# A change to a kernel

A Trainium2 kernel in Tile. Each change is traced through the code before it is run; then its result is given, and at the end why.

## The inputs

From the reference program:

~~~python
D_MODEL = 1024
BATCH = 1
SEQ = 128
DEPTH = 1
DEC_BATCH = 1
DEC_SEQ = 1024
PAST_LEN = 128
GRID_W = 64
HEAD_DIM = 64
N_HEADS = 4
ATTN_W = N_HEADS * 2 * HEAD_DIM
LRU_W = D_MODEL // 4
LRU_BLOCKS = 4
LRU_BW = LRU_W // LRU_BLOCKS
CONV_W = 4
FOURIER_W = D_MODEL // 4
FOURIER_GROUPS = 4
FOURIER_GW = FOURIER_W // FOURIER_GROUPS
MIX_W = ATTN_W + LRU_W + FOURIER_W
IN_W = 3 * ATTN_W + 2 * LRU_W + FOURIER_W
FFN_HIDDEN = -(-8 * D_MODEL // (3 * 256)) * 256
ROPE_BASE = 10000.0
RG_C = 8.0
Q_BLOCK = 128
EPS = 1e-6
kernel_name = "hybrid_diff_lru_fourier_prefix_dit_step"
_drawn_inputs = setup_inputs
def setup_inputs(seed: int = 0) -> dict:
    key = jax.random.key(seed)
    ks = jax.random.split(key, 26)
    f32 = jnp.float32
    D = D_MODEL
    def nrm(k, shape, s=1.0):
        return jax.random.normal(k, shape, f32) * s
    a_c = jax.random.uniform(ks[23], (DEPTH, 2, LRU_W), f32, minval=0.9, maxval=0.999)
    s = a_c ** (1.0 / RG_C)
    lru_lambda = jnp.log(s) - jnp.log1p(-s)
    return {
        'x_prompt': nrm(ks[0], (BATCH, SEQ, D)),
        'x_sample': nrm(ks[1], (DEC_BATCH, DEC_SEQ, D)),
        'cache_k': nrm(ks[2], (DEC_BATCH, DEPTH, PAST_LEN, N_HEADS, 2, HEAD_DIM)),
        'cache_v': nrm(ks[3], (DEC_BATCH, DEPTH, PAST_LEN, N_HEADS, 2 * HEAD_DIM)),
        'state_lru': nrm(ks[4], (DEC_BATCH, DEPTH, 2, LRU_W), 0.5),
        'c': nrm(ks[5], (DEC_BATCH, D)),
        'c_ctx': nrm(ks[6], (D,)),
        'w_mod': nrm(ks[7], (DEPTH, D, 6 * D), 0.5 * D ** -0.5),
        'b_mod': nrm(ks[8], (DEPTH, 6 * D), 0.01),
        'g_pre_mix': 1.0 + nrm(ks[9], (DEPTH, D), 0.05),
        'g_post_mix': 1.0 + nrm(ks[10], (DEPTH, D), 0.05),
        'g_pre_ffn': 1.0 + nrm(ks[11], (DEPTH, D), 0.05),
        'g_post_ffn': 1.0 + nrm(ks[12], (DEPTH, D), 0.05),
        'w_in': nrm(ks[13], (DEPTH, D, IN_W), D ** -0.5),
        'w_out': nrm(ks[14], (DEPTH, MIX_W, D), MIX_W ** -0.5),
        'w_lambda': nrm(ks[15], (DEPTH, 4, HEAD_DIM), 0.1),
        'g_subln': 1.0 + nrm(ks[16], (DEPTH, 2 * HEAD_DIM), 0.05),
        'conv_w': nrm(ks[17], (DEPTH, CONV_W, LRU_W), CONV_W ** -0.5),
        'conv_b': nrm(ks[18], (DEPTH, LRU_W), 0.01),
        'lru_wa': nrm(ks[19], (DEPTH, 2, LRU_BLOCKS, LRU_BW, LRU_BW), LRU_BW ** -0.5),
        'lru_ba': nrm(ks[20], (DEPTH, 2, LRU_W), 0.01),
        'lru_wx': nrm(ks[21], (DEPTH, 2, LRU_BLOCKS, LRU_BW, LRU_BW), LRU_BW ** -0.5),
        'lru_bx': nrm(ks[22], (DEPTH, 2, LRU_W), 0.01),
        'lru_lambda': lru_lambda,
        'w_gate_up': nrm(ks[24], (DEPTH, D, 2 * FFN_HIDDEN), D ** -0.5),
        'w_down': nrm(ks[25], (DEPTH, FFN_HIDDEN, D), FFN_HIDDEN ** -0.5),
    }
def setup_inputs(seed=0):
    import zlib
    import numpy as np
    out = dict(_drawn_inputs(seed))
    spreads = {}
    factors = {'cache_k': 6.989,
     'cache_v': 5.817,
     'state_lru': 4.466,
     'g_post_mix': 3.618,
     'g_pre_ffn': 2.936,
     'g_post_ffn': 4.088,
     'w_lambda': 2.893,
     'g_subln': 6.435,
     'lru_ba': 46.308,
     'lru_bx': 8.0}
    for name, (base, spread) in spreads.items():
        noise = np.random.default_rng([zlib.crc32(name.encode()), seed]).standard_normal(out[name].shape)
        drawn = base * np.exp(spread * noise) if base else spread * noise
        out[name] = __import__('jax').numpy.asarray(drawn.astype(out[name].dtype))
    for name, factor in factors.items():
        out[name] = (out[name] * factor).astype(out[name].dtype)
    return out
~~~

## The kernel

This version passes the check below. Parts that the changes do not touch are left out, as marked.

~~~python
import math
from collections import deque
import numpy as np
import concourse.bass as bass
import concourse.tile as tile
from concourse import mybir
F32 = mybir.dt.float32
F32R = mybir.dt.float32r
AF = mybir.ActivationFunctionType
OP = mybir.AluOpType
AX = mybir.AxisListType
PSUM = bass.MemoryType.PSUM
P = 128
D = 1024
NL = 1024
NP = 128
T = NL + NP
NT = T // P
KT = D // P
CW = 384
# ... lines 21 to 26 stand in the diff
RG_C = 8.0
GAP = 3
TL = NL + GAP + NP
LCH = TL // 3
UNITS = [("xf", 0, 0), ("xf", 1, 0), ("k", 0, 0), ("k", 0, 1), ("k", 1, 0), ("k", 1, 1),
         ("q", 0, 0), ("q", 0, 1), ("xr", 0, 0), ("gr", 0, 0), ("xr", 1, 0), ("gr", 1, 0),
         ("q", 1, 0), ("q", 1, 1)]
_BASE = {"xr": 1536, "gr": 1792, "xf": 2048}
NU = len(UNITS)
_V = {}
# ... lines 37 to 43 left out
def _tables():
# ... lines 45 to 50 left out
    t["dft_l"] = dl.reshape(4, 2, P, 256).transpose(2, 0, 1, 3)
# ... lines 52 to 54 left out
    for b in range(2):
        s = slice(b * 64, b * 64 + 64)
# ... lines 57 to 69 left out
    ang = (rc[:, None, :] * inv[None, :, None]).astype(f32).reshape(32, NL)
# ... lines 71 to 74 left out
def _layout(inp):
# ... lines 76 to 79 left out
    cols = []
    for kind, u, p in UNITS:
        if kind in _BASE:
            cols.append(_BASE[kind] + u * P + r)
        else:
            cols.append((512 if kind == "k" else 0) + (4 * u + r % 4) * 64
                        + r // 64 * 32 + p * 16 + r // 4 % 16)
    w = a["w_in"][0]
    wu = w[:, np.concatenate(cols)].reshape(KT, P, 14, P).transpose(2, 1, 0, 3)
    o["w_in_u"] = wu.reshape(14, P, D)
# ... lines 90 to 97 stand in the diff
    o["w_mod1"] = wm[:, 2048:]
    col = lambda v: v.reshape(-1, P).T
    vec = [col(a["b_mod"][0]), col(a["g_pre_mix"][0]), col(a["g_post_mix"][0]),
           col(a["g_pre_ffn"][0]), col(a["g_post_ffn"][0]), col(a["g_subln"][0]),
           a["conv_w"][0].reshape(4, 2, P).transpose(2, 1, 0).reshape(P, 8),
           col(a["conv_b"][0]), col(a["lru_ba"][0]), col(a["lru_bx"][0]),
           col(a["lru_lambda"][0]), col(a["state_lru"][0, 0]),
           np.stack([a["c"][0].reshape(KT, P), a["c_ctx"].reshape(KT, P)], 2)
           .transpose(1, 0, 2).reshape(P, 16)]
    o["vec"] = np.concatenate(vec, 1)
    bd = np.zeros((P, 2, 2, 2, P), np.float32)
    for gi, n in enumerate(("lru_wa", "lru_wx")):
        for u in range(2):
            for b in range(2):
                s = slice(b * 64, b * 64 + 64)
                bd[s, :, gi, u, s] = a[n][0, :, 2 * u + b].transpose(1, 0, 2)
    o["lru_w"] = bd
    ck = a["cache_k"][0, 0].reshape(P, 8, 2, 2, 16).transpose(3, 2, 4, 1, 0).reshape(64, 8, P)
    o["cache_kt"] = np.concatenate([ck, ck], 0)
    o["cache_v"] = a["cache_v"][0, 0].reshape(P, 512)
    o["w_lambda"] = a["w_lambda"][0].reshape(1, 256)
# ... lines 119 to 132 left out
_OUTS = {"y": (T, D), "new_k": (P, 512), "new_v": (P, 512), "new_h": (2, 256)}
def _body(tc, nc, A):
    PE, ACT, DVE, POOL, SP = nc.tensor, nc.scalar, nc.vector, nc.gpsimd, nc.sync
    def pool(name, bufs=1, side="left", space=None, **kw):
        if space is not None:
            kw["space"] = space
        return tc.alloc_tile_pool(name=name, bufs=bufs, side=side, **kw)
    def rdma(eng, out, in_):
        f = lambda v: v.bitcast(F32) if v.dtype == F32R else v
        eng.dma_start(f(out), f(in_))
    def copy(eng, out, in_):
        if eng is ACT:
            ACT.activation(out, in_, AF.Copy)
        else:
            eng.tensor_copy(out, in_)
    def lo(out, x, hi, eng=DVE):
        eng.tensor_tensor(out, x, hi.bitcast(F32), op=OP.subtract)
    def rstd(out, ssq, n, eps_ap=None):
        POOL.tensor_scalar(out, ssq, 1.0 / n, EPS if eps_ap is None else eps_ap,
                           op0=OP.mult, op1=OP.add)
        POOL.tensor_tensor(out, out, mhalf[:, :out.shape[1]], op=OP.pow)
    def mm3(out, wh, wl, xh, xl, first, last):
        PE.matmul(out, wh, xl, start=first, stop=False)
        PE.matmul(out, wh, xh, start=False, stop=False)
        PE.matmul(out, wl, xh, start=False, stop=last)
    QH, QL, KH, KL = [tc.dram_tile([512, NL], F32, name=n) for n in ("QH", "QL", "KH", "KL")]
    VS = tc.dram_tile([T, 512], F32, name="VS")
    QHP, QLP, KHP, KLP = [tc.dram_tile([64, 8, P], F32, name=n) for n in ("QHP", "QLP", "KHP", "KLP")]
    MH = tc.dram_tile([D, T], F32, name="MH")
# ... lines 162 to 167 stand in the diff
    vec = cp.tile([P, NV], F32, name="vec")
    ident = cp.tile([P, P], F32, name="ident")
    mhalf = cp.tile([P, 16], F32, name="mhalf")
    M = cp.tile([P, 2, 48], F32, name="M")
    S1 = cp.tile([P, 2, KT], F32, name="S1")
    S2 = cp.tile([P, 2, KT], F32, name="S2")
    nlam = cp.tile([P, 1], F32, name="nlam")
    gsub = cp.tile([P, 1], F32, name="gsub")
    V = {k: vec[:, s:e] for k, (s, e) in _V.items()}
# ... lines 177 to 189 left out
    def load_x(t):
        n, i = divmod(t, 3)
        if i == 0:
            xch[n] = st.tile([P, 3, D], F32, name=f"x{n}", tag="x", bufs=4)
        xts[t] = xch[n][:, i]
        SP.dma_start(xts[t], A["x"][t * P:(t + 1) * P])
    def load_raw(i):
        raws[i] = wp.tile([P, D], F32, name=f"raw{i}", tag="raw", bufs=2)
        SP.dma_start(raws[i], A["w_in_u"][i])
# ... lines 199 to 201 left out
    def split_lo(i):
        r = raws.pop(i).rearrange("p (k c) -> p k c", c=P)
        lo(wsl[i][:, 1], r, wsl[i][:, 0])
    def split_hi(i):
        w = wsl[i] = wp.tile([P, 2, KT, P], F32R, name=f"w{i}", tag="w", bufs=4)
        copy(ACT, w[:, 0], raws[i].rearrange("p (k c) -> p k c", c=P))
    def mod_mm(bank, w, k):
        n = w.shape[1] // 4
        for j in range(4):
            PE.matmul(bank[32 * j:32 * j + 32, :n], cm[:, k], w[:, n * j:n * j + n],
                      start=(k == 0), stop=(k == KT - 1), tile_position=(0, 32 * j))
    def mod_rows(bank, pl, name, w):
        rows = pl.tile([P, 512], F32, name=f"rows{name}", tag="rows", bufs=1)
        copy(DVE, rows[:, :w], bank[:, :w])
        return rows
    def mod_cols(rows, name, c0, w, tag):
# ... lines 218 to 222 left out
        cs = slice(c0 // P, c0 // P + 4 * nb)
        bm = V["b_mod"][:, cs].rearrange("p (j b) -> p j b", b=nb)
        for r in range(2):
            DVE.tensor_tensor(M[:, r, cs].rearrange("p (j b) -> p j b", b=nb),
                              bv[:, :, :, r], bm, op=OP.add)
    SP.dma_start(vec, A["vec"])
    SP.dma_start(ident, A["ident"])
    POOL.memset(mhalf, -0.5)
    zero = st.tile([P, P], F32, name="zero")
    DVE.memset(zero, 0.0)
    POOL.memset(cm, 0.0)
    ACT.activation(cm[:, :, 0:2], V["cond"].rearrange("p (k r) -> p k r", r=2), AF.Silu)
    wm = {}
    def load_wm0(s, q):
        t = wm[s, q] = st.tile([P, 2, 2, 256], F32, name=f"wm{s}{q}", tag="wm", bufs=6)
        SP.dma_start(t.rearrange("p k g c -> p (k g c)"),
                     A["w_mod0"][s, :, D * q:D * (q + 1)])
    ssx = st.tile([P, NT], F32, name="ssx")
    rsx = st.tile([P, NT], F32, name="rsx")
    junk = hh[:, KT - 1, 0:D]
    def square_x(t):
        c = slice(t, t + 1)
        ACT.activation(junk, xts[t], AF.Square, accum_out=ssx[:, c])
        rstd(rsx[:, c], ssx[:, c], D)
    def norm_x(t):
        DVE.tensor_scalar(xts[t], xts[t], rsx[:, t:t + 1], None, op0=OP.mult)
    psu = [[s0.tile([P, 512], F32, name=f"pu{u}{n}") for n in range(NCH)] for u in range(2)]
    turned = {}
    def turn_x(n, k0, k1, u, m):
        b = turned[n, k0] = psu[u][m]
        for i in range(3):
            for k in range(k0, k1):
                PE.transpose(b[:, i * P:(i + 1) * P],
                             xts[3 * n + i][:, k * P:(k + 1) * P], ident)
    def take_x(n, k0, k1, eng):
        if n not in xT:
            xT[n] = st.tile([P, KT, CW], F32, name=f"xT{n}", tag="x", bufs=4)
        copy((DVE, ACT)[eng], xT[n][:, k0], turned[n, k0][:, :CW])
    us = {}
    def modulate(n, k):
        u = us[n, k] = st.tile([P, CW], F32, name=f"u{n}_{k}", tag="u", bufs=3)
        c0 = n * CW
        for a, b, r in ([(0, CW, 0)] if n < 2 else [(0, 256, 0), (256, CW, 1)]):
# ... lines 266 to 268 left out
            DVE.tensor_scalar(u[:, a:b], x, s, h, op0=OP.mult, op1=OP.add)
    def rest(n, k, eng):
        c = slice(n * CW, (n + 1) * CW)
        lo(hl[:, k, c], us.pop((n, k)), hh[:, k, c], (DVE, POOL)[eng])
    rows0 = {}
    def mod0_mm(s):
        bank = aux(f"mod0{s}", "a")
        for k in range(KT):
            w = wm.pop((s, k // 2)) if k % 2 else wm[s, k // 2]
            for j in range(4):
                PE.matmul(bank[32 * j:32 * j + 32, :P], cm[:, k],
# ... lines 280 to 282 left out
        copy(DVE, rows0[s], bank[:, :P])
    def mod0_cols(s):
        bt = aux(f"modt0{s}", "b")
        PE.transpose(bt[:, :P], rows0.pop(s), ident)
        ks = slice(2 * s, 2 * s + 2)
        v = lambda x: x.rearrange("p (g k) -> p g k", g=2)[:, :, ks]
        bv = bt[:, :P].rearrange("p (g j q) -> p g j q", g=2, j=2)
        for r in range(2):
            DVE.tensor_tensor(v(M[:, r, 0:16]), bv[:, :, :, r], v(V["b_mod"][:, 0:16]), op=OP.add)
            DVE.scalar_tensor_tensor(S1[:, r, ks], M[:, r, 8 + 2 * s:10 + 2 * s], 1.0,
                                     V["g_pre_mix"][:, ks], op0=OP.add, op1=OP.mult)
    def unit_step(n, k):
        for u in range(2):
            mm3(psu[u][n][:, :CW], wsl[u][:, 0, k], wsl[u][:, 1, k],
                hh[:, k, n * CW:(n + 1) * CW], hl[:, k, n * CW:(n + 1) * CW],
                k == 0, k == KT - 1)
    def warm(n):
        b = aux(f"warm{len(warmed)}", "b")
        warmed.append(b)
        for _ in range(n):
            PE.matmul(b[:, :P], zero, zero, start=True, stop=True)
    wl = st.tile([P, 4, 64], F32, name="wl")
    def load_lambda():
        src = A["w_lambda"]
        SP.dma_start(wl.rearrange("p a b -> p (a b)"),
                     bass.AP(tensor=src.tensor, offset=src.offset, ap=[[0, P], [1, 256]]))
    warmed = []
    issue = {"D": warm, "E": load_lambda, "X": load_x, "M": load_wm0, "L": load_raw, "Q": square_x, "N": norm_x, "T": turn_x,
             "C": take_x, "A": mod0_mm, "B": mod0_cols, "W": split_hi, "V": split_lo,
# ... lines 312 to 314 left out
    def mod_gen(mb):
        w = {}
        def load(i):
            s, k = divmod(i, KT)
            w[i] = mb.tile([P, D], F32, name=f"wmb{i}", tag="wmb", bufs=3)
            SP.dma_start(w[i], A["w_mod1"][k * P:(k + 1) * P, s * D:(s + 1) * D])
        for i in range(2):
            load(i)
        for _ in range(7):
            yield
        for s in range(4):
            bank = aux(f"modb{s}", "b")
            for k in range(KT):
# ... lines 328 to 330 left out
                mod_mm(bank, w.pop(i), k)
                yield
            rows = mod_rows(bank, mb, f"b{s}", 256)
            yield
            mod_cols(rows, f"b{s}", 2048 + s * D, 256, "b")
            yield
        for r in range(2):
            DVE.scalar_tensor_tensor(S2[:, r], M[:, r, 32:40], 1.0, V["g_pre_ffn"],
                                     op0=OP.add, op1=OP.mult)
        DVE.tensor_scalar(S2, S2, math.sqrt(D), None, op0=OP.mult)
        gt = mb.tile([P, 2, 2, KT], F32, name="gt")
        for g, (kk, n) in enumerate(((16, "g_post_mix"), (40, "g_post_ffn"))):
            for r in range(2):
                DVE.scalar_tensor_tensor(gt[:, g, r], M[:, r, kk:kk + 8], math.sqrt(D), V[n],
                                         op0=OP.mult, op1=OP.mult)
        yield
        bt = aux("gtt", "b")
        PE.transpose(bt[0:32, 0:P], gt.rearrange("p g r k -> p (g r k)"), ident)
        gs = mb.tile([32, P], F32, name="gs")
        copy(DVE, gs, bt[0:32, 0:P])
# ... lines 351 to 353 left out
    def store_mix(stage, k, src, parts=3, full=None):
        w = T // parts
        for q in range(parts):
            c = slice(q * w, (q + 1) * w)
            if full is None:
# ... lines 359 to 362 left out
            copy(ACT, mh, src[:, c])
            yield
            lo(ml, src[:, c], mh)
# ... lines 366 to 370 left out
    def fft_gen(f):
        ld = {}
        for n, shp in (("dft_g", [P, 2, P]), ("dft_p", [P, 2, P]), ("alt_row", [1, 256]),
                       ("alt_col", [P, 2]), ("dft_l", [P, 4, 2, 256])):
            ld[n] = f.tile(shp, F32, name=n)
            SP.dma_start(ld[n], A[n])
        dg, dp, dl = ld["dft_g"], ld["dft_p"], ld["dft_l"]
        for _ in range(5):
            yield
        g = f.tile([P, 4, 2, 256], F32, name="fg")
# ... lines 381 to 546 left out
    def rope_gen(f, isk, u, a, b):
# ... lines 548 to 562 left out
        for p_, (m, o, op) in enumerate(((a, b, OP.subtract), (b, a, OP.add))):
            for c0, c1 in ((0, HT), (HT, T)):
# ... lines 565 to 579 left out
                for (dst, dstp), t_ in ((dh, yh), (dl, yl)):
                    d4 = dst.rearrange("(u h q r) t -> u q r h t", u=2, h=4, q=2)[u, p_]
                    if e < w:
                        dp = dstp.rearrange("(q r) (u h) t -> u q r h t", u=2, q=2)[u, p_]
# ... lines 584 to 586 left out
    class Queue:
        def __init__(self, wait):
            self.wait, self.ready, self.items = wait, 0.0, deque()
        def step(self):
# ... lines 591 to 612 left out
    P_ = {}
    def evac(i, ps):
        kind, u, p = UNITS[i]
        src = ps[:, :, :CW]
        if kind == "xf":
            copy(DVE if u else ACT, xft[u].rearrange("p (n c) -> p n c", c=CW), src)
        elif kind == "xr":
            if u == 0:
# ... lines 621 to 625 left out
                rs = P_["res"] = pool("res", side="right")
# ... lines 627 to 662 left out
    DVE.tensor_reduce(dt, pr, axis=AX.X, op=OP.add)
    ACT.activation(dt, dt, AF.Exp)
    DVE.tensor_tensor(nlam, dt[:, 1:2], dt[:, 0:1], op=OP.subtract)
    DVE.tensor_scalar(nlam, nlam, LI, None, op0=OP.subtract)
# ... lines 667 to 683 left out
            r = wp.tile([P, 4, 256], F32, name=f"vr{half}{q}", tag="raw", bufs=2)
# ... lines 685 to 709 left out
        for half, src in ((0, KH), (1, KL)):
# ... lines 711 to 721 left out
        for half, (s0, s1) in ((0, (QH, QL)), (1, (QL, QH))):
# ... lines 723 to 739 left out
    def v_tile(half, t, b):
        cs = slice(256 * half, 256 * half + 256)
# ... lines 742 to 751 left out
                  wp.tile([P, D], F32, name=f"vs{t}", tag="raw", bufs=2)[:, :256])
# ... lines 753 to 773 left out
        for _ in range(n):
# ... lines 775 to 807 left out
        DVE.tensor_reduce(nm, s, axis=AX.XY, op=OP.max, negate=True)
# ... lines 809 to 831 left out
    def tgroup(n, g, eng, extra=None):
# ... lines 833 to 855 left out
    def osquare(n):
        d = U[n]
        o = d["o"]
        jk = aw.tile([P, P], F32, name=f"jk{n}", tag="jk", bufs=1)
        so = aw.tile([P, 1], F32, name=f"so{n}", tag="so", bufs=4)
        ACT.activation(jk, o, AF.Square, accum_out=so)
# ... lines 862 to 866 left out
        POOL.tensor_scalar(e0, s0, EPS, s0, op0=OP.mult, op1=OP.mult)
# ... lines 868 to 899 left out
        for k0, k1 in ks:
# ... lines 901 to 909 left out
        SP.dma_start(dst, bass.AP(tensor=s.tensor, offset=s.offset, ap=[[0, P], [1, D]]))
# ... lines 911 to 918 left out
    def rstd2(v):
        POOL.tensor_scalar(v[:, 0:1], v[:, 0:1], v[:, 1:2], D * EPS, op0=OP.add, op1=OP.add)
        POOL.tensor_tensor(v[:, 0:1], v[:, 0:1], mhalf[:, 0:1], op=OP.pow)
# ... lines 922 to 924 left out
            otm[t] = mo.tile([P, 2, 512], F32, name=f"tm{t}", tag="tm", bufs=2)
        ACT.activation(otm[t][:, n], opsum[t][n], AF.Square, accum_out=ovec[:, t, n:n + 1])
    def oproj_post1(t):
        o, tm, v = opsum.pop(t), otm[t], ovec[:, t]
# ... lines 929 to 936 left out
        (SP if t < NT - 1 else ACT).dma_start(X1[t * P:(t + 1) * P], xt[t])
        rstd2(v[:, 2:4])
    def oproj_post2(t):
        tm, v = otm[t], ovec[:, t]
        x = xt[t].rearrange("p (n c) -> p n c", c=512)
        for n in range(2):
            DVE.tensor_scalar(tm[:, n], x[:, n], v[:, 2:3], None, op0=OP.mult)
    opsum = {}
    def op_gen():
        for t in range(NT):
            opsum[t] = [op[t % 2].tile([P, 512], F32, name=f"op{t}{n}", tag=f"op{n}")
                        for n in range(2)]
            for ki, _ in enumerate(oproj_mm(t, opsum[t])):
# ... lines 950 to 956 left out
    def prompt_gen():
# ... lines 958 to 964 left out
        for half, ss in ((0, (KHP, QHP, QLP)), (1, (KLP, QLP, QHP))):
            for dst, src in zip((kp, *qp), ss):
                rdma(SP, g8(dst)[64 * half:64 * half + 64], src)
# ... lines 968 to 981 left out
        DVE.tensor_reduce(nm, s, axis=AX.X, op=OP.max, negate=True)
        e = big("ep", "p0")
        for i in range(2):
            yield
            for g in range(4 * i, 4 * i + 4):
                ACT.activation(g8(e)[:, g], s[:, g], AF.Exp, bias=nm[:, g:g + 1],
                               accum_out=ss[:, g:g + 1])
        s0, s1 = ss[:, 0:8:2], ss[:, 1:8:2]
        DVE.reciprocal(c, s1)
        DVE.scalar_tensor_tensor(c, c, nlam, s0, op0=OP.mult, op1=OP.mult)
        w, o = big("wtp", "wt"), big("op", "wt")
        hd = lambda x, h: x[:, h * P:(h + 1) * P]
        for h in range(NH):
            DVE.scalar_tensor_tensor(hd(w, h), g8(e)[:, 2 * h + 1], c[:, h:h + 1], g8(e)[:, 2 * h],
                                     op0=OP.mult, op1=OP.add)
        yield
        b = aux_free("tpp")
        for h in range(NH):
            PE.transpose(hd(b, h), hd(w, h), ident)
        copy(DVE, o[:, 512:1024], b)
        yield
        b = aux_free("opp")
        for h in range(NH):
            PE.matmul(hd(b, h), hd(o, 4 + h), hd(vp, h) if h < 2 else hd(vst[:, 7], h - 2),
                      start=True, stop=True)
        for h in range(NH):
            ACT.activation(o[:, 1024:], hd(b, h), AF.Square, accum_out=so[:, h:h + 1])
        DVE.scalar_tensor_tensor(c, s0, EPS, s0, op0=OP.mult, op1=OP.mult)
        DVE.scalar_tensor_tensor(so, so, 1.0 / P, c, op0=OP.mult, op1=OP.add)
        POOL.tensor_tensor(so, so, mhalf[:, :NH], op=OP.pow)
        yield
        for h in range(NH):
            DVE.tensor_scalar(hd(o, 4 + h), hd(b, h), so[:, h:h + 1], None, op0=OP.mult)
        yield
        b = aux_free("onp")
        for h in range(NH):
            PE.transpose(hd(b, h), hd(o, 4 + h), ident)
        for i in range(2):
# ... lines 1020 to 1023 left out
            DVE.scalar_tensor_tensor(ml, x, gsub, mh.bitcast(F32), op0=OP.mult, op1=OP.subtract)
# ... lines 1025 to 1030 left out
    def play(ops):
        for x in ops.split():
            if x[0] == "v":
                v_steps(int(x[1:]))
            elif x[0] == "p":
# ... lines 1036 to 1040 left out
    before, after_ = PRE.split("r")
# ... lines 1042 to 1048 left out
    for n in range(N + 7):
        a, t_, v, c = n, n - 3, n - 4, n - 6
        if n == LEAD:
# ... lines 1052 to 1056 left out
            woh = wo.tile([P, KT, D], F32R, name="woh")
            wol = wo.tile([P, KT, D], F32R, name="wol")
# ... lines 1059 to 1061 left out
            G1 = mx.tile([P, D], F32, name="G1")
            ovec = mx.tile([P, NT, 4], F32, name="ovec")
# ... lines 1064 to 1107 left out
        if has(n - 1):
            coef(n - 1)
            if not on_dve:
                weights(n - 1, POOL)
# ... lines 1112 to 1118 left out
        elif has(c):
# ... lines 1120 to 1139 left out
        if has(a) and units[a][1] == 6 and units[a][0] + 1 < NH:
            cache_lo(units[a][0] + 1)
    tp.release()
    al.release()
    aw.release()
    kv.release()
    PT, NS0, NS, HK, HK0, KO2, HQ = (5, 4), 4, 7, (7, 7), (2, 3), 5, 1
    CN = [64 * n for n in PT]
    CO = [0, CN[0]]
# ... lines 1149 to 1156 stand in the diff
    t2, t3 = [ring.tile([P, 512], F32, name=n) for n in ("t2", "t3")]
    slots = [ring.tile([P, 2, 512], F32R, name=f"gu{i}") for i in range(NS0)]
    mo = pool("mo", side="right")
    avp = pool("av", side="right", reuse_waits="tile")
    AV = [[avp.tile([P, 7, 4, CN[0]], F32R, name=f"av0{h}") for h in range(2)]]
    def load_gu(v):
        SP.dma_start(raw[v % 2].rearrange("p a c -> p (a c)"), A["w_gu"][VIS[v][0]])
    PRODS = (0, 3, 1, 4, 6, 2, 5)
    def weight_sums(v):
        r = raw[v % 2]
        POOL.tensor_tensor(t3, r[:, 1, 512:], r[:, 1, :512], op=OP.subtract)
        POOL.tensor_tensor(t2, t3, r[:, 0, :512], op=OP.add)
        POOL.tensor_tensor(r[:, 1, :512], r[:, 1, :512], r[:, 0, :512], op=OP.subtract)
    def prep(q):
        v, p = divmod(q, 7)
        if v >= NV_:
            return
        r = raw[v % 2]
        if q == 0:
            weight_sums(0)
        b11, b21, b12, b22 = r[:, 0, :512], r[:, 0, 512:], r[:, 1, :512], r[:, 1, 512:]
        src = (b11, t2, b21, t3, b12, b21, b22)[p]
        w = slots[q % NS]
        copy(ACT, w[:, 0], src)
        lo(w[:, 1], src, w[:, 0])
        if p == 2:
            POOL.tensor_tensor(b21, b21, t2, op=OP.subtract)
        elif p == 5 and v + 1 < NV_:
            weight_sums(v + 1)
        elif p == 6 and v + 2 < NV_:
            load_gu(v + 2)
    def token_split(dst, u, i, vs, src):
        c = slice(64 * i, 64 * i + 64)
        copy(ACT, dst[0][:, vs, :, c], src)
        lo(dst[1][:, vs, :, c], src, dst[0][:, vs, :, c])
    def token_operands1(dst, u, i):
        token_split(dst, u, i, slice(0, 2), u[:, 0:4:2])
        token_split(dst, u, i, slice(2, 3), u[:, 3:4])
    def token_sums(u):
        a11, a21, a12, a22 = [u[:, j] for j in range(4)]
        POOL.tensor_tensor(a22, a21, a22, op=OP.add)
        POOL.tensor_tensor(a21, a11, a21, op=OP.subtract)
        POOL.tensor_tensor(a11, a22, a11, op=OP.subtract)
        POOL.tensor_tensor(a12, a12, a11, op=OP.subtract)
    def token_operands2(dst, u, i):
        token_split(dst, u, i, slice(3, 7), u)
    hu, hb = {}, {}
    def h2_turn(t, q):
        tm = otm[t].rearrange("p n c -> p (n c)")
        hb[t, q] = b = dn.tile([P, 512], F32, name=f"ot{t}{q}", tag="dn")
        for i in range(4):
            k = 4 * q + i
            PE.transpose(b[:, i * P:(i + 1) * P], tm[:, k * P:(k + 1) * P], ident)
    def h2_mod(t, q):
        r = 0 if t < 8 else 1
        if q == 0:
            hu[t] = mo.tile([P, 4, 4, 64], F32, name=f"ou{t}", tag="ou", bufs=2)
        u, b = hu[t], hb.pop((t, q))
        for i in range(4):
# ... lines 1216 to 1220 left out
            else:
                DVE.tensor_scalar(o, x, S2[:, r, k:k + 1], M[:, r, 24 + k:25 + k],
                                  op0=OP.mult, op1=OP.add)
# ... lines 1224 to 1228 left out
    rstd2(ovec[:, 0])
# ... lines 1230 to 1233 left out
    for t, ki in opg:
        if ki == 6 and t + 2 < NT:
# ... lines 1236 to 1250 left out
        if ki == 7:
            oproj_sq(t, 1)
            rstd2(ovec[:, t])
# ... lines 1254 to 1266 left out
            if t + 2 < NT:
# ... lines 1268 to 1277 left out
    slots += [sl.tile([P, 2, 512], F32R, name=f"gu{i}") for i in range(NS0, NS)]
    raw.append(sl.tile([P, 2, D], F32, name="raw_gu1"))
    load_gu(1)
    fp = pool("ffn", reuse_waits="tile")
    AV.append([fp.tile([P, 7, 4, CN[1]], F32R, name=f"av1{h}") for h in range(2)])
    LEADQ = 4
    gb, nbank, banks = None, 0, [0, 1, 2, 3]
    def bank(name):
        nonlocal nbank
        i = banks[nbank % len(banks)]
        nbank += 1
        pl, tag = (ga, f"g{i}") if i < 4 else (gb, f"g{i}") if i < 6 else (dn, "dn")
        return pl.tile([P, 512], F32, name=name, tag=tag)
    def product(q, c):
        a, w = PRODS[q % 7], slots[q % NS]
        ah, al_ = AV[c]
        n = CN[c]
        b = bank(f"g{q}_{c}")[:, :n]
        for k in range(4):
            ks = slice(k * P, (k + 1) * P)
            mm3(b, w[:, 0, ks], w[:, 1, ks], ah[:, a, k, :n], al_[:, a, k, :n], k == 0, k == 3)
        return b
    TMP = {}
    def after(q, cs, bs):
        v, p = divmod(q, 7)
        c0, c1 = CO[cs[0]], CO[cs[-1]] + CN[cs[-1]]
        flat = lambda x: x.rearrange("p (t c) -> p t c", c=64)
        def tile_(tag, w, bufs):
            if TMP.get(tag, (None,))[0] != v:
                TMP[tag] = v, fp.tile([P, w], F32, name=f"{tag}{v}", tag=tag, bufs=bufs)
            return TMP[tag][1]
        def tmp(tag, a=c0, b=c1):
            return flat(tile_(tag, CO[1] + CN[1], 1)[:, a:b])
        def half(h, a=c0, b=c1):
            return (tile_("hf", 2 * (CO[1] + CN[1]), 2)[:, 2 * a:2 * b]
                    .rearrange("p (t h c) -> p t h c", h=2, c=64)[:, :, h])
        for c, b in zip(cs, bs):
            w = CO[c], CO[c] + CN[c]
            b = flat(b)
            add = lambda out, x: DVE.tensor_tensor(out, b, x, op=OP.add)
            if p == 0:
                copy(ACT, tmp("s1", *w), b)
            elif p == 1:
                add(tmp("u2", *w), tmp("s1", *w))
            elif p == 2:
                add(half(0, *w), tmp("s1", *w))
            elif p == 3:
                add(tmp("u3", *w), tmp("u2", *w))
            elif p == 4:
                add(half(1, *w), tmp("u3", *w))
                add(tmp("u2", *w), tmp("u2", *w))
            elif p == 5:
                add(tmp("u3", *w), tmp("u3", *w))
            else:
                add(tmp("u2", *w), tmp("u2", *w))
        if p == 2:
            ACT.activation(half(0), half(0), AF.Silu)
        elif p == 5:
            ACT.activation(tmp("u3"), tmp("u3"), AF.Silu)
            POOL.tensor_tensor(half(1), half(1), tmp("u3"), op=OP.mult)
        elif p == 6:
            DVE.tensor_tensor(half(0), half(0), tmp("u2"), op=OP.mult)
            SP.dma_start(HB[2 * c0 // P:2 * c1 // P, :, VIS[v][0]].rearrange("t p c -> p t c"),
                         TMP["hf"][1][:, 2 * c0:2 * c1].rearrange("p (t c) -> p t c", c=P))
    def second_chunk():
        def staged(t):
            u = hu[t] = mo.tile([P, 4, 4, 64], F32, name=f"ub{t}", tag="tm", bufs=2)
            SP.dma_start(u.rearrange("p a k c -> p (a k c)"), H2B[t - PT[0]])
        staged(5)
        for t in (7, 5, 8, 6):
            token_operands1(AV[1], hu[t], t - PT[0])
            token_sums(hu[t])
            yield
            yield
            yield
            token_operands2(AV[1], hu[t], t - PT[0])
            yield
# ... lines 1355 to 1395 stand in the diff
                    prep(nprep)
                    nprep += 1
                if q == 4:
                    op[0].release()
                    gb = pool("gb", space=PSUM, reuse_waits="tile")
                    banks += [4, 5]
                bs = [product(q, c) for c in c_]
                if q in (H8, H8 + 1):
                    h2_turn(8, q - H8)
                    h2_mod(8, q - H8)
                if q == 13:
                    banks += [6, 7]
# ... lines 1408 to 1493 stand in the diff
    dq.release()
    sl.release()
    gb.release()
    dn.release()
    ga.release()
    cp.release()
def kernel(**inputs):
    import concourse.bacc as _bacc
    from concourse.bass_utils import run_bass_kernel_spmd as _run
    arrays = _layout(inputs)
    nc = _bacc.Bacc("TRN2", target_bir_lowering=False, num_devices=1)
    A = {}
    for n, a in arrays.items():
        A[n] = nc.dram_tensor("in_" + n, a.shape, mybir.dt.from_np(a.dtype), kind="ExternalInput").ap()
    for n, s in _OUTS.items():
        A[n] = nc.dram_tensor("out_" + n, s, F32, kind="ExternalOutput").ap()
    with tile.TileContext(nc) as tc:
        with tc.manual_schedule():
            _body(tc, nc, A)
    r = _run(nc, [{"in_" + n: a for n, a in arrays.items()}], core_ids=[0]).results[0]
    y = r["out_y"]
    return (y[NL:].reshape(1, NP, D), y[:NL].reshape(1, NL, D),
            r["out_new_k"].reshape(1, 1, NP, NH, 2, 64), r["out_new_v"].reshape(1, 1, NP, NH, 128),
            r["out_new_h"].reshape(1, 1, 2, 256))
~~~

## The check

Each version is built for the chip and then run in the instruction-level simulator with its race detector on. The run must end, and the outputs must be finite and agree with the reference within bounds. A version can fail by a data race, a semaphore race, a deadlock, NaN or inf, wrong values, a read of memory that it has not written, or a refusal by the build. The simulator fills memory that was never written with NaN and refuses most reads of bytes that still belong to an earlier tile. Tile gives a tile its slot at its first write; tiles of one tag take their slots in the order in which the code first writes them, while other ready work may be reordered; a deadlock over slots is found when the kernel is built. The race detector takes semaphore waits and drains, with what follows from them, as order. Queue order serves between TensorE's matmuls and transposes, except in the row-tile case below; on another engine it does not order a compute instruction's write after an earlier compute instruction's read, whatever the distance. It also counts as data races, when nothing orders them, two engines on one PSUM bank and 32-partition quadrant, reads included; two matmuls from different row tiles of one tiling mode into one bank and quadrant; and two Pool instructions in which different Q7 cores both read or both write the same 16 partitions, the cores being counted from each operand's start partition. A wait on an engine's compute instruction covers its earlier compute instructions. Most reads of SBUF or PSUM bytes last written under another tensor's name are refused, padding included.

## Change 1, to the kernel above

~~~diff
--- before.py
+++ after.py
@@ -21,6 +21,7 @@
 NCH = T // CW
 HID = 2816
 NJ = HID // P
+NK = NJ // 2
 NH = 4
 EPS = 1e-6
 LI = 0.8 - 0.6 * math.exp(-0.3 * 0)
@@ -90,8 +91,8 @@
     o["w_in_v"] = w[:, 1024:1536].reshape(KT, P, 2, 256).transpose(2, 1, 0, 3).reshape(2, P, 2 * D)
     g = a["w_gate_up"][0].reshape(KT, P, 2, NJ, P).transpose(3, 2, 1, 0, 4)
     o["w_gu"] = g.reshape(NJ, 2, P, D).transpose(0, 2, 1, 3).reshape(NJ, P, 2 * D)
-    o["w_down"] = (a["w_down"][0].reshape(NJ // 2, 2, P, 2, 512).transpose(0, 3, 2, 1, 4)
-                   .reshape(NJ, P, D))
+    o["w_down"] = (a["w_down"][0].reshape(2, NK, P, 2, 512).transpose(1, 2, 0, 3, 4)
+                   .reshape(NK, P, 4 * 512))
     o["w_out"] = a["w_out"][0]
     wm = a["w_mod"][0]
     o["w_mod0"] = wm[:, :2048].reshape(KT, P, 2, 4, 256).transpose(3, 1, 0, 2, 4).reshape(4, P, 4 * D)
@@ -162,6 +163,8 @@
     ML = tc.dram_tile([D, T], F32, name="ML")
     X1 = tc.dram_tile([T, D], F32, name="X1")
     HB = tc.dram_tile([NT, P, NJ, P], F32, name="HB")
+    HS = [tc.dram_tile([8, P, NK, P], F32, name=f"HS{i}") for i in range(2)]
+    WT = tc.dram_tile([NK, P, 4 * 512], F32, name="WT")
     H2B = tc.dram_tile([2, P, D], F32, name="H2B")
     GR = tc.dram_tile([2, 16, P], F32, name="GR")
     cp = pool("const")
@@ -1149,8 +1152,8 @@
     VIS = [(g, (0,)) for g in range(3)]
     for g in range(3, NJ):
         VIS.append((g, (0, 1)))
-        if g in (6, 10, 14):
-            VIS.append((g // 4 - 1, (1,)))
+        if g in (5, 7, 9):
+            VIS.append((g // 2 - 2, (1,)))
     NV_ = len(VIS)
     ring = pool("ring", side="right")
     raw = [ring.tile([P, 2, D], F32, name="raw_gu0")]
@@ -1355,41 +1358,100 @@
             yield
             if t == 5:
                 staged(6)
+    def down_weight_sums(j, step):
+        if step == 0:
+            TW[:] = [mo.tile([P, 2, 512], F32, name=f"tw{j}{i}", tag="tm", bufs=2) for i in range(2)]
+            for i in range(2):
+                SP.dma_start(TW[i].rearrange("p a c -> p (a c)"), A["w_down"][j, :, D * i:D * i + D])
+            return
+        b11, b12, b21, b22 = [TW[i][:, k] for i in range(2) for k in range(2)]
+        if step == 1:
+            POOL.tensor_tensor(b22, b22, b12, op=OP.subtract)
+            POOL.tensor_tensor(b12, b12, b11, op=OP.subtract)
+        else:
+            POOL.tensor_tensor(b11, b11, b22, op=OP.add)
+            POOL.tensor_tensor(b21, b21, b11, op=OP.subtract)
+            for i in range(2):
+                SP.dma_start(WT[j, :, D * i:D * i + D], TW[i].rearrange("p a c -> p (a c)"))
+    def hidden_sums(j, step):
+        if step == 0:
+            SA[:] = [mo.tile([P, 8, P], F32, name=f"sa{j}{i}", tag="ou", bufs=2) for i in range(2)]
+            SP.dma_start(SA[0], HB[0:8, :, j].rearrange("t p c -> p t c"))
+            return
+        pair = lambda x: x[:, :8 * P].rearrange("p (r e c) -> p r e c", e=2, c=P)
+        flat = lambda x: x.rearrange("p t c -> p (t c)")
+        (a11, a21), (a12, a22) = [[pair(x)[:, :, e] for e in range(2)]
+                                  for x in (flat(SA[0]), TMP_H[0])]
+        s1, s4 = [SA[1][:, 4 * i:4 * i + 4] for i in range(2)]
+        if step == 1:
+            POOL.tensor_tensor(s1, a21, a22, op=OP.add)
+            POOL.tensor_tensor(a21, a11, a21, op=OP.subtract)
+        else:
+            POOL.tensor_tensor(a11, s1, a11, op=OP.subtract)
+            POOL.tensor_tensor(s4, a12, a11, op=OP.subtract)
+            for i in range(2):
+                SP.dma_start(HS[i][:, :, j].rearrange("t p c -> p t c"), SA[i])
+    TW, SA, TMP_H = [], [], [None]
+    WSRC = ((0, 0), (1, 0), (0, 2), (1, 3), (1, 1), (1, 2), (0, 3))
+    NDP = len(WSRC)
+    def hsrc(p, r):
+        k0, k1 = slice(0, NK), slice(NK, NJ)
+        if r == 4:
+            return HB[8, :, k0 if p in (0, 4) else k1]
+        return (HB[2 * r, :, k0], HS[0][2 * r], HB[2 * r, :, k1], HS[0][2 * r + 1], HS[1][r],
+                HB[2 * r + 1, :, k1], HS[1][4 + r])[p]
+    runs = []
+    for p in range(NDP):
+        rs = list(range(4))
+        if p % 2 == 0:
+            rs = [4] + rs if p == 6 else rs + [4]
+        runs += [(p, r) for r in rs]
+    NR = len(runs)
     dw, dstage = [], {}
+    NLD = (NK + 1) // 2
     def load_d(i):
-        if i < NJ:
-            r = (raw[1][:, 0], raw[1][:, 1], raw[0][:, 0])[i % 3]
-            n, j = divmod(i, NJ // 2)
-            dstage[i] = r
-            SP.dma_start(r, A["w_down"][2 * j + n])
+        if i < NDP * NLD:
+            p, li = divmod(i, NLD)
+            m = min(2, NK - 2 * li)
+            r = dstage[i] = (raw[1][:, 0], raw[1][:, 1], raw[0][:, 0], raw[0][:, 1])[i % 4]
+            src, c = WSRC[p]
+            SP.dma_start(r[:, :512 * m].rearrange("p (j c) -> p j c", c=512),
+                         (WT if src else A["w_down"])[2 * li:2 * li + m, :, 512 * c:512 * c + 512]
+                         .rearrange("j p c -> p j c"))
     def split_d(i):
-        if i < 2 * NJ:
-            r, w = dstage[i // 2][:, i % 2 * 512:i % 2 * 512 + 512], dw[i % len(dw)]
+        p, j = divmod(i, NK)
+        if p < NDP:
+            li = NLD * p + j // 2
+            r, w = dstage[li][:, j % 2 * 512:j % 2 * 512 + 512], dw[i % (2 * NK)]
             copy(ACT, w[:, 0], r)
             lo(w[:, 1], r, w[:, 0])
-            if i % 2:
-                load_d(i // 2 + 3)
+            if j % 2 or j == NK - 1:
+                load_d(li + 4)
     hid, hraw = {}, {}
-    def load_h(t, i):
-        r = hraw[t, i] = dp.tile([P, NJ // 2, P], F32, name=f"hr{t}{i}{len(hid)}", tag="hr", bufs=2)
-        SP.dma_start(r, HB[t, :, NJ // 2 * i:NJ // 2 * (i + 1)])
-    def split_h(t, i):
-        h = hid[t, i] = dp.tile([P, 2, NJ // 2, P], F32R, name=f"hd{t}{i}{len(hid)}", tag="hd", bufs=4)
-        r = hraw.pop((t, i))
-        copy(ACT, h[:, 0], r)
-        lo(h[:, 1], r, h[:, 0])
+    def load_h(k):
+        if k < NR:
+            r = hraw[k] = dp.tile([P, NK, P], F32, name=f"hr{k}", tag="hr", bufs=2)
+            SP.dma_start(r, hsrc(*runs[k]))
+    def split_h(k):
+        if k < NR:
+            h = hid[k] = dp.tile([P, 2, NK, P], F32R, name=f"hd{k}", tag="hd", bufs=3)
+            r = hraw.pop(k)
+            copy(ACT, h[:, 0], r)
+            lo(h[:, 1], r, h[:, 0])
     nprep = NS0
     extra = second_chunk()
     H8 = 4
+    sums_d, sums_h = 0, None
     for v, (g, cs) in enumerate(VIS):
         last = v == NV_ - 1
+        whole = len(cs) == 2
         for c_ in ([(c,) for c in cs] if last else [cs]):
             if last and c_ == (1,):
                 avp.release()
                 dp = pool("dp", side="right", reuse_waits="tile")
-                load_h(0, 0)
-                G2 = [dp.tile([P, D], F32, name="G2"), raw[0][:, 1]]
-                fv = dp.tile([P, NT, 2], F32, name="fv")
+                load_h(0)
+                load_h(1)
+                dw += [dp.tile([P, 2, 512], F32R, name=f"dw{i}") for i in range(2, 8)] + slots
             for p in range(7):
                 q = 7 * v + p
                 while nprep <= q + LEADQ:
@@ -1408,86 +1470,131 @@
                 after(q, c_, bs)
                 if extra is not None and next(extra, 1):
                     extra = None
+                if sums_h is not None and p in (2, 3) and not (last and c_ == (1,)):
+                    hidden_sums(sums_h, p - 1)
+                    if p == 3:
+                        sums_h = None
+                if whole and not last and v >= 3 and sums_d < NK and p in (0, 4, 5):
+                    down_weight_sums(sums_d, max(p - 3, 0))
+                    sums_d += p == 5
+                if g >= NK and whole and p == 5 and (not last or c_ == (1,)):
+                    hidden_sums(g - NK, 0)
+                if g >= NK and whole and p == 6 and (not last or c_ == (1,)):
+                    sums_h, TMP_H[0] = g - NK, TMP["hf"][1]
                 if v == NV_ - 2 and p == 3:
                     load_d(0)
                     load_d(1)
                 if last and c_ == (0,):
                     if p == 0:
-                        dw += [mo.tile([P, 2, 512], F32R, name=f"dw{i}", tag="tm" if i < 2 else "ou",
-                                       bufs=2) for i in range(4)] + slots
+                        dw += [mo.tile([P, 2, 512], F32R, name=f"dw{i}", tag="tm", bufs=2)
+                               for i in range(2)]
                     if p == 3:
                         load_d(2)
-                    if 1 <= p <= 4:
-                        split_d(p - 1)
+                        load_d(3)
+                    if p in (2, 4):
+                        split_d(p // 2 - 1)
                 elif last:
-                    if p == 1:
-                        load_h(0, 1)
-                    if p == 4:
-                        split_h(0, 0)
-                    if p > 0:
-                        split_d(p + 3)
+                    split_d(p + 2)
+                    if p == 3:
+                        split_h(0)
         if v == 2:
             assert extra is None
+    assert sums_d == NK and sums_h == NK - 1
+    hidden_sums(sums_h, 1)
+    hidden_sums(sums_h, 2)
     fp.release()
     dq = pool("dq", reuse_waits="tile")
-    dw += [dq.tile([P, 2, 512], F32R, name=f"dw{i}") for i in range(len(dw), 24)]
-    fg = [dq.tile([P, 512], F32, name=f"fg{t}") for t in range(NT)]
+    acc = {(r, n): dq.tile([P, 512], F32, name=f"acc{r}{n}") for r in range(4) for n in range(4)}
+    dw += [dq.tile([P, 2, 512], F32R, name=f"dw{i}") for i in range(15, 20)]
+    dw += [mo.tile([P, 2, 512], F32R, name=f"dw{i}", tag="ou", bufs=2) for i in (20, 21)]
+    G2 = [dq.tile([P, D], F32, name=f"G2{r}") for r in range(2)]
+    fv = dq.tile([P, NT, 2], F32, name="fv")
+    jk = dp.tile([P, 512], F32, name="fj")
+    acc[4, 0], acc[4, 1] = t2, t3
     xr = {}
     def load_x1(t):
-        xr[t] = dp.tile([P, D], F32, name=f"xr{t}", tag="xr", bufs=2)
+        xr[t] = dq.tile([P, D], F32, name=f"xr{t}", tag="xr", bufs=2)
         SP.dma_start(xr[t], X1[t * P:(t + 1) * P])
-    def post(t, n, b):
-        gt = G2[0 if t < 8 else 1][:, 512 * n:512 * n + 512]
-        ACT.activation(t2, b, AF.Square, accum_out=fv[:, t, n:n + 1])
-        f = t3 if n else fg[t]
-        DVE.tensor_tensor(f, b, gt, op=OP.mult)
-        if n:
-            rstd2(fv[:, t])
-            x = xr[t].rearrange("p (n c) -> p n c", c=512)
-            for i, y in enumerate((fg[t], t3)):
-                DVE.scalar_tensor_tensor(x[:, i], y, fv[:, t, 0:1], x[:, i], op0=OP.mult, op1=OP.add)
-                if t == 0:
-                    SP.dma_start(A["y"][t * P:(t + 1) * P, 512 * i:512 * i + 512], x[:, i])
-            if t > 0:
-                SP.dma_start(A["y"][t * P:(t + 1) * P], xr[t])
-    runs = [(0, t) for t in range(NT)] + [(1, t) for t in reversed(range(NT))]
+    def norm_half(t, n, a, eng=DVE):
+        ACT.activation(jk, a, AF.Square, accum_out=fv[:, t, n:n + 1])
+        eng.tensor_tensor(a, a, G2[0 if t < 8 else 1][:, 512 * n:512 * n + 512], op=OP.mult)
+    def out_tile(t, a0, a1):
+        rstd2(fv[:, t])
+        x = xr[t].rearrange("p (n c) -> p n c", c=512)
+        for i, y in enumerate((a0, a1)):
+            DVE.scalar_tensor_tensor(x[:, i], y, fv[:, t, 0:1], x[:, i], op0=OP.mult, op1=OP.add)
+            if t == 6:
+                SP.dma_start(A["y"][t * P:(t + 1) * P, 512 * i:512 * i + 512], x[:, i])
+        if t != 6:
+            SP.dma_start(A["y"][t * P:(t + 1) * P], xr[t])
+    def down_after(p, r, b):
+        def add(out, x):
+            DVE.tensor_tensor(out, b, x, op=OP.add)
+        if r == 4:
+            x, y = acc[4, 0], acc[4, 1]
+            if p == 0:
+                copy(ACT, x, b)
+            elif p == 2:
+                add(y, x)
+                norm_half(8, 0, y, POOL)
+            elif p == 4:
+                add(x, x)
+            else:
+                add(x, x)
+                norm_half(8, 1, x)
+                out_tile(8, y, x)
+            return
+        c11, c12, c21, c22 = [acc[r, n] for n in range(4)]
+        if p == 0:
+            copy(ACT, c11, b)
+        elif p == 1:
+            add(c12, c11)
+        elif p == 2:
+            add(c11, c11)
+            norm_half(2 * r, 0, c11, POOL)
+        elif p == 3:
+            add(c21, c12)
+        elif p == 4:
+            add(c22, c21)
+            add(c12, c12)
+            norm_half(2 * r + 1, 1, c22, POOL)
+        elif p == 5:
+            add(c21, c21)
+            norm_half(2 * r + 1, 0, c21)
+            out_tile(2 * r + 1, c21, c22)
+        else:
+            add(c12, c12)
+            norm_half(2 * r, 1, c12)
+            out_tile(2 * r, c11, c12)
     done = None
-    for i, (n, t) in enumerate(runs):
-        nxt = None
-        if n == 0 and t + 1 < NT:
-            nxt = t + 1
-        elif n == 1 and 0 < t < NT - 1:
-            nxt = t - 1
-        b = bank(f"d{n}_{t}")
-        for j in range(NJ):
-            if i == 0 and j + 10 < NJ:
-                split_d(j + 10)
-            if j == 0:
-                if nxt is not None and i:
-                    load_h(nxt, 0)
-                    load_h(nxt, 1)
-                if n:
-                    load_x1(t)
-            if i == 0 and j == 2:
-                split_h(0, 1)
-            if i == 0 and j in (6, 8):
-                load_h(nxt, int(j > 6))
-            if i == 0 and j == 11:
+    ndw = 9
+    for k, (p, r) in enumerate(runs):
+        b = bank(f"d{p}_{r}")
+        for j in range(NK):
+            if k == 0 and j < 2:
+                split_d(ndw)
+                ndw += 1
+            if j == 1:
+                if done is not None:
+                    down_after(*done)
+                if k > 0:
+                    load_h(k + 1)
+            if j == (5 if k else 7):
+                split_h(k + 1)
+            if k == 0 and j == 9:
                 grow(G2[0], 1, 0)
                 grow(G2[1], 1, 1)
-            if nxt is not None and j in ((14, 18) if i == 0 else (8, 14)):
-                split_h(nxt, int(j > 8 if i else j > 14))
-            if j == 1 and done is not None:
-                post(*done)
-            if (n, t) == (0, 7) and j in (16, 18):
-                split_d(NJ + (j - 16) // 2)
-            h = hid[t, j // 11]
-            w = dw[(NJ * n + j) % len(dw)]
-            mm3(b, h[:, 0, j % 11], h[:, 1, j % 11], w[:, 0], w[:, 1], j == 0, j == NJ - 1)
-            if (n, t) == (0, NT - 1) and j > 0:
-                split_d(NJ + 2 + j - 1)
-        done = t, n, b
-    post(*done)
+            if j == 6 and (p == 5 or p == 6):
+                load_x1((2 * r + 1 if p == 5 else 2 * r) if r < 4 else 8)
+            if (11 * k + j) % 3 == 2 and (k or j > 7) and ndw < NK * (p + 2):
+                split_d(ndw)
+                ndw += 1
+            w = dw[(NK * p + j) % (2 * NK)]
+            h = hid[k]
+            mm3(b, h[:, 0, j], h[:, 1, j], w[:, 0], w[:, 1], j == 0, j == NK - 1)
+        done = p, r, b
+    assert ndw >= NK * NDP
+    down_after(*done)
     dp.release()
     mo.release()
     ring.release()
~~~

### Trace

1. The diff, hunk by hunk.
 - `NK = 11`. `w_down` becomes `[11,128,2048]`, column block `2*khalf+n`.
 - New DRAM tiles `HS[0..1]` `[8,128,11,128]` and `WT` `[11,128,2048]`.
 - `VIS` moves the chunk-1 visits of groups 0 to 2 to follow g = 5, 7, 9.
 - New `down_weight_sums` (tag `tm`) and `hidden_sums` (tag `ou`); new `hsrc`, `runs`, `load_d`, `split_d`, `load_h`, `split_h`.
 - The gate loop calls these and rebuilds `dw`; `avp` gives way to `dp`.
 - The down loop becomes seven products over `acc` tiles in `dq`, with `t2`/`t3` serving tile 8.

2. Does the weight algebra hold? `TW[i][:, k]` is half i of the rows and half k of the columns, so b11, b12, b21, b22 are in order. Step 1 gives b22 := B22-B12 and b12 := B12-B11. Step 2 gives b11 := B11+B22-B12 and b21 := B21-b11. WT blocks 0 to 3 are thus T2, T1, -T4, T3. `WSRC` then selects B11, T2, B21, T3, T1, -T4, B22.

3. The hidden side: `pair` splits 1024 columns into (r,e,c), tile 2r+e. s1 = A21+A22, a21 := A11-A21 (S3), a11 := s1-A11 (S2), s4 = A12-S2. `HS[0][2*r]` is S2, `HS[0][2*r+1]` S3, `HS[1][r]` S1 and `HS[1][4+r]` S4. `hsrc` gives A11, S2, A12, S3, S1, A22, S4 for p = 0..6.

4. Combination: c11=P1; c12=P1+S2T2=U2; c11 += A12B21; c21=U2+S3T3=U3; c22=U3+S1T1; c12=U2+S1T1; c21 += A22(-T4); c12 += S4B22. These are Winograd's four results. Tile 8: x=k0·B11, y=x+k1·B21, x += k0·T1 giving k0·B12, then x += k1·B22. It uses k0 for p in (0, 4) and k1 for 2 and 6, as `hsrc` says. No sign is wrong.

5. Is each sum made exactly once? `VIS` has 25 entries; the one-chunk visits after g=5, 7, 9 are v=6, 9, 12 and carry groups 0, 1, 2. Whole visits from v=3 that are not last begin 3, 4, 5, 7, 8, 10, 11, 13, 14, 15, 16: eleven, so `sums_d == NK`. For g=11..21, `hidden_sums(g-11, 0)` runs at p=5, and steps 1 and 2 at p=2, 3 of the next visit. For g=20 that is the last visit under `c_ == (0,)`. For g=21 step 0 comes under `c_ == (1,)`, and `sums_h` is 10 after the loop, matching the assertion; its steps precede `fp.release()`.

6. Are HB bytes present at that load? `HB[0:8, :, j]` with j ≤ 10 needs both chunks of group j. Groups 0 to 2 finish at v=12 and group 10 at v=13; g=11 is v=14. Tile tracks the DRAM accesses. `HB[8]` and the k1 half of HB are read only in the down loop, after every visit.

7. Does `TMP["hf"][1]` survive until its late read? `hf` has two slots. Visit v+1 takes the other one at p=2; v+2 asks for this one at its p=2, after the read at v+1, p=3. In the last visit both chunks share one tile because `TMP[tag][0]` equals v. All 1024 columns are written by p=6.

8. Could `ou` or `tm` slots deadlock? The `ou` tiles of `h2_mod` and the `ub` tiles end by v=2, where `extra is None` is asserted; the first TW use is v=3. SA tiles are replaced at p=5, after their stores at p=3. Both kinds are 4096 bytes, as are the `dw` tiles that take these tags later. dw20 and dw21 are created after `hidden_sums(sums_h, 2)`. Every release precedes the next claim in program order.

9. Raw staging: `load_d(0)`, `load_d(1)` at v=23, p=3 overwrite `raw[1]`. By then `nprep <= q + LEADQ` has run preps through visit 24's first, so visit 23's are all issued. `load_d(2)`, `load_d(3)` at the last visit's p=3 overwrite `raw[0]`, whose seventh prep is issued then. Stage li is reloaded by `load_d(li + 4)`, the same of four slots, right after its final split. For li=5 only 512 columns arrive, and only j=10 (even, first half) is read.

10. The `dw` indices: 0 and 1 exist at p=0 of the last visit; `range(2, 8)` plus seven slots gives 15, five more 20, two more 22. `split_d(8)` at p=6 writes `slots[0]`, last used by product p=0 of chunk 1, issued earlier. Nine are split before the down loop, then 9 and 10 at j=0, 1 of k=0.
 Product p=0 spans k=0..4: extra splits are 1, 4, 4, then up to 2 until the cap of 22. In a four-run product there are at least 14 chances for 11 splits. The middle p=3 thus reaches 55 before p=4, and p=5 reaches 77. The cap `NK * (p + 2)` keeps a split on product p-1's slots. The final assertion holds.

11. Hidden tiles: loads 0 and 1 use two `hr` slots; split 0 frees one at p=3, split 1 at k=0, j=7; load 2 comes at k=1, j=1, split 2 at j=5. `hd` needs two live of three. At k=31 both calls stop at `NR`.

12. Space: `avp` held 2·7·4·320·4 = 71680. `dp` holds 2·5632 + 3·11264 + 6·4096 + 2048 = 71680, an exact replacement. `fp` held 57344 + 9216 + 6912 = 73472; `dq` takes 32768 + 20480 + 8192 + 8192 + 72, under 69800. Neither grows past what was there.

13. Engine legality and PSUM: `norm_half` on POOL touches only `acc` and `G2`, both in SBUF, which respects the Trainium skill's PSUM page, where GpSimd has no PSUM access. Each add reads one PSUM operand and one SBUF operand on VectorE. A bank has a single reader engine per run, after its matmul group. Pool operands all start at partition 0, so each core stays on its own 16 partitions, and the "not a barrier" warning of the Trainium skill's GPSIMD page meets no cross-core read.

14. Tail: `grow` fills both G2 tiles at k=0, well before p=2's first use; its body is partly left out. For tile 2r+1, fv column 1 is written at p=4 and column 0 at p=5; for 2r, at p=2 and p=6; both columns precede `rstd2`. Tile 8 likewise. `load_x1` at j=6 precedes `out_tile` at the next run's j=1. Runs end with r=3, tile 6, and the closing `down_after`.

15. Precision: each product keeps three split passes with fp32 sums. The added cancellation is one level, the kind already used for the gate. A modest risk remains, since the bounds are not printed.

16. Weighing: no fault was found. The riskiest new access is the late POOL read of `hf`, closed by `if p == 3: sums_h = None` ahead of that slot's next claim. Residual doubt lies in numerical bounds and the exact-fit `dp`. The forecast is a pass.

Verdict before the run: it passes the check (chance of passing: 87 in 100).

### Result

The version passed the check. It also gave the right result on a Trainium2 chip.

## Why change 1 passed

A near version produced NaN or inf:

~~~text
NonfiniteError: HB_71 has 49152 nan elements, 37.5%
~~~

From that version to this one:

~~~diff
--- before.py
+++ after.py
@@ -1153,6 +1153,6 @@
     for g in range(3, NJ):
         VIS.append((g, (0, 1)))
-        if g in (6, 10, 14):
-            VIS.append((g // 4 - 1, (1,)))
+        if g in (5, 7, 9):
+            VIS.append((g // 2 - 2, (1,)))
     NV_ = len(VIS)
     ring = pool("ring", side="right")
~~~

The riskiest place is the new early read of `HB`. `hidden_sums` loads `HB[0:8, :, j]` at p = 5 of the visit with g = j + 11, long before the down loop. For j = 0, 1, 2 the last three of those eight tiles come from the chunk-1 visits of `VIS`. The line `if g in (5, 7, 9):` puts them at v = 6, 9 and 12, while j = 2 is loaded at g = 13, v = 16.

The near version kept `if g in (6, 10, 14):`. There group 2's chunk 1 ran at v = 17, after g = 14, but j = 2 was loaded at g = 13, v = 15. Chunk 0 has 320 columns of two tokens each, which `after` stores as tiles 0 to 4. Tiles 5, 6 and 7 were unwritten: 3·128·128 = 49152 of 131072 elements, 37.5%, exactly the message. Groups 0 and 1 were in time there too (v = 7 and 12, loads at v = 13 and 14).

The kernel before the change also held (6, 10, 14). It was safe because `HB` was first read in the last visit, by `load_h(0, 0)`.

The rule is the check's: memory never written holds NaN. Dependency tracking orders a read behind earlier writes, not behind a write that the code issues later.

The trace in hindsight. Step 6 decided it: it compares the end of groups 0 to 2 at v = 12 with the first `hidden_sums` visit, v = 14, and step 5's visit list supports it. The near run broke just that order, though step 16 ranked the `hf` read as riskiest.

Step 9 is loosely worded on one point: `raw[0]`, "whose seventh prep is issued then", which can be read as issued at p = 3. At p = 2, q = 170, and the loop preps up to 170 + 4 = 174, the seventh; the load at p = 3 comes later still, so the conclusion stands.

The pass settles the open doubts on numerical bounds and on the exactly filled `dp` space. Step 14 leaned on `grow`, whose body is left out.

To carry over. When a change reads a DRAM buffer earlier than before, list for each group the visit that writes its last chunk and the visit that now loads it, including groups whose second chunk is deferred.
